# A change to a kernel

A Trainium2 kernel in raw Bass. Each change is traced through the code before it is run; then its result is given, and at the end why.

## The inputs

From the reference program:

~~~python
D_MODEL = 1024
BATCH = 1
SEQ = 512
DEPTH = 1
EPS = 1e-6
CONV_WIDTH = 4
N_BRANCHES = 3
GMLP_WIDTH = D_MODEL
GMLP_GROUPS = 8
GMLP_GROUP_DIM = GMLP_WIDTH // GMLP_GROUPS
GMLP_CHUNK = 128
LRU_WIDTH = D_MODEL
LRU_HEADS = 8
LRU_HEAD_DIM = LRU_WIDTH // LRU_HEADS
LRU_C = 8.0
SSD_WIDTH = D_MODEL
SSD_HEAD_DIM = 64
SSD_HEADS = SSD_WIDTH // SSD_HEAD_DIM
SSD_GROUPS = 4
SSD_HEADS_PER_GROUP = SSD_HEADS // SSD_GROUPS
SSD_STATE = 128
SSD_CHUNK = 128
SSD_CONV_DIM = SSD_WIDTH + 2 * SSD_GROUPS * SSD_STATE
MLP_HIDDEN = 4 * D_MODEL
GMLP_IN = 2 * GMLP_WIDTH
LRU_IN = 2 * LRU_WIDTH
SSD_IN = SSD_WIDTH + SSD_CONV_DIM + SSD_HEADS
GATE_IN = N_BRANCHES * D_MODEL
D_IN = GMLP_IN + LRU_IN + SSD_IN + GATE_IN
SPLIT_POINTS = (GMLP_IN,
                GMLP_IN + LRU_IN,
                GMLP_IN + LRU_IN + SSD_WIDTH,
                GMLP_IN + LRU_IN + SSD_WIDTH + SSD_CONV_DIM,
                GMLP_IN + LRU_IN + SSD_IN)
DEPTH_2 = 2
MEM_LEN = 256
D_FF = 2816
def setup_inputs(seed=0):
    out = dict(first_inputs(seed))
    for name, value in second_inputs(seed + 1).items():
        if name != "x":
            out[name + "_2"] = value
    return out
def setup_inputs(seed=0):
    import zlib
    import numpy as np
    out = dict(_drawn_inputs(seed))
    spreads = {}
    factors = {'lru_b_r': 5.982,
     'lru_b_i': 3.912,
     'ffn1_norm_2': 5.429,
     'mix_norm_2': 3.491,
     'conf_dw_b_2': 6.214,
     'conf_ln_g_2': 36.245,
     'conf_ln_b_2': 36.623,
     'xa_norm_2': 8.0,
     'mem_norm_2': 8.0,
     'ffn2_norm_2': 8.0,
     'final_norm_2': 32.283}
    for name, (base, spread) in spreads.items():
        noise = np.random.default_rng([zlib.crc32(name.encode()), seed]).standard_normal(out[name].shape)
        drawn = base * np.exp(spread * noise) if base else spread * noise
        out[name] = __import__('jax').numpy.asarray(drawn.astype(out[name].dtype))
    for name, factor in factors.items():
        out[name] = (out[name] * factor).astype(out[name].dtype)
    return out
~~~

## The kernel

This version passes the check below. Parts that the changes do not touch are left out, as marked.

~~~python
from contextlib import ExitStack
import numpy as np
import concourse.bass as bass
from concourse import mybir
P = 128
S = 512
D = 1024
KT = D // P
NB = S // P
MEM = 256
EPS = 1e-6
LN_EPS_2 = 1e-5
# ... lines 13 to 15 left out
HEADS2, IDXH = 8, 4
# ... lines 17 to 27 left out
BATCHES = [
# ... lines 29 to 33 left out
    [("ffn1_norm_2", 16), ("mix_norm_2", 16), ("xa_norm_2", 16), ("mem_norm_2", 16), ("ffn2_norm_2", 16)],
# ... lines 35 to 37 left out
for _b, _items in enumerate(BATCHES):
# ... lines 39 to 48 left out
for _l in range(2):
    for _i, _n in enumerate(FFN_PARTS):
        PHASES += [(f"f1u{_l}{_i}", _n, 8), (f"f1d{_l}{_i}", 4, _n)]
    PHASES += [(f"kidx{_l}", 1, 8), (f"qidx{_l}", 1, 8), (f"conv{_l}", 5, 8), (f"q{_l}", 2, 8), (f"k{_l}", 2, 8), (f"vv{_l}", 2, 8),
               (f"xk{_l}", 4, 8), (f"xv{_l}", 4, 8),
               (f"mwo{_l}", 4, 8), (f"xq{_l}", 4, 8), (f"xo{_l}", 4, 8)]
    for _i, _n in enumerate(FFN_PARTS):
        PHASES += [(f"f2u{_l}{_i}", _n, 8), (f"f2d{_l}{_i}", 4, _n)]
P0, NPAIR, KTS = {}, {}, {}
_at = 0
for _name, _n, _k in PHASES:
    P0[_name], NPAIR[_name], KTS[_name] = _at, _n, _k
# ... lines 61 to 65 left out
BY_TOKEN = [P0[f"{_n}{_l}"] + _i for _n in ("vv", "xv") for _l in range(2) for _i in range(NPAIR[f"{_n}{_l}"])]
# ... lines 67 to 109 left out
        self.sem, self.name, self.n = sem, name, 0
    def mark(self, *key):
        self.n += 1
        Signal.marks[self.name, key] = self.n
        return 1
    def at(self, *key):
        return Signal.marks.get((self.name, key), 1)
# ... lines 117 to 122 left out
def cut(t, i, n=S):
    if isinstance(i, int):
        return t[:, i * n:(i + 1) * n]
    return t[:, bass.ds(i * n, n)]
def build_program(nc, A, out):
    names = [n for n, _, _ in PHASES]
    last_pair = TOTAL - 1
    with ExitStack() as ctx:
# ... lines 131 to 157 left out
        arena_at = (nc.sbuf_base + 31) // 32 * 32
        arena = sb("arena", [P, size])
        mix_shape = [P, KT // 2, 4, HALF]
        key_shape = [P, KT, INDEX]
        key_hi = nc.alloc_sbuf_tensor_at("key_hi", key_shape, F32R, offset=arena_at + 14 * S * 4)
        key_lo = nc.alloc_sbuf_tensor_at("key_lo", key_shape, F32R, offset=arena_at + (14 * S + KT * INDEX) * 4)
# ... lines 164 to 169 stand in the diff
        def tmp(i, n=S):
            return temps[:, i * S:i * S + n]
        def at(off, *shape):
            n = int(np.prod(shape))
            assert off + n <= size, (off, shape, size)
            v = arena[:, off:off + n]
            if len(shape) == 1:
                return v
            dims = "abcd"[:len(shape)]
            return v.rearrange(f"p ({' '.join(dims)}) -> p {' '.join(dims)}", **dict(zip(dims[:-1], shape[:-1])))
# ... lines 180 to 187 left out
        s_mm, s_free = sem("s_panels_multiplied"), sem("s_pairs_evacuated")
# ... lines 189 to 194 left out
        full = signal("s_bank_full")
# ... lines 196 to 209 left out
        values_a, values_v = signal("s_memory_values_hi"), signal("s_memory_values_lo")
        xa_v, xa_a = signal("s_cross_vector"), signal("s_cross_act")
# ... lines 212 to 219 left out
        T = S
# ... lines 221 to 255 left out
        memn = arena[:, 0:8 * MEM]
# ... lines 257 to 281 left out
        mem_rstd = at(20 * T, MEM)
        xq = arena[:, 6 * T:14 * T]
        xk = arena[:, 14 * T:18 * T]
        xv = at(22 * T, 2, D)
        xp = [at(26 * T + i * MEM, MEM) for i in range(2)]
        xv_flat = arena[:, 22 * T:26 * T]
        def source(name, i):
            nk = KTS[name]
            l = int(name[-1]) if name[-1].isdigit() else 0
            def columns(W, c0, r0=0):
                v = W[r0:r0 + nk * P, bass.ds(c0, 256)].rearrange("(k p) n -> p k n", p=P)
                hk = nk // 2
                return [((slice(0, hk), slice(0, 256)), v[:, 0:hk, :]), ((slice(hk, nk), slice(0, 256)), v[:, hk:nk, :])]
            def two(W1, c1, W2, c2):
                return [((slice(0, 8), slice(0, P)), W1[:, bass.ds(c1, P)].rearrange("(k p) n -> p k n", p=P)),
                        ((slice(0, 8), slice(P, 256)), W2[:, bass.ds(c2, P)].rearrange("(k p) n -> p k n", p=P))]
# ... lines 298 to 310 left out
            if name == "dt":
                v = w_in[:, F_DT:F_DT + 16].rearrange("(k p) n -> p k n", p=P)
                return [((slice(a, a + 4), slice(0, 16)), v[:, a:a + 4, :]) for a in (0, 4)]
# ... lines 314 to 327 left out
            if n == "kidx":
                v = w2[:, 3072:3136].rearrange("(k p) n -> p k n", p=P)
                w = w2[:, 3136:3140].rearrange("(k p) n -> p k n", p=P)
                return [((slice(0, 8), slice(0, 64)), v), ((slice(0, 8), slice(64, INDEX)), w)]
# ... lines 332 to 334 left out
            W, c0 = {"mwo": ("w_out_2", 0), "xk": ("xa_wkv_2", 0), "xv": ("xa_wkv_2", D), "xq": ("xa_wq_2", 0),
                     "xo": ("xa_wo_2", 0)}[n]
# ... lines 337 to 339 left out
        steps = [(b, hh) for b in range(NB) for hh in range(HEADS2)]
# ... lines 341 to 352 left out
        last_selection = {i: n for n, i in enumerate((1, 5, 7, 9, 11, 13, 15, 17, 19), 7)}
# ... lines 354 to 373 left out
        adds = {x: a for a, x in enumerate(x for x in products if x[1])}
# ... lines 375 to 377 left out
        def side_of(name):
# ... lines 379 to 383 left out
            return 1 - int(name[-1]) if name[:-1] in ("xk", "xv", "mwo", "xq", "xo") else 0
        def normed_for(name):
            return (y_hi, y_lo) if side_of(name) else (xn_hi, xn_lo)
        def inner_of(name):
            return (xn_hi, xn_lo) if side_of(name) else (y_hi, y_lo)
        def norm_buffers(r):
            return (y_hi, y_lo) if 6 <= r <= 10 else (xn_hi, xn_lo)
        def rope_tile(key):
            kind_, t = key
# ... lines 393 to 398 stand in the diff
            return G[2 * (P0[f"xk{l}"] % 2) + k]
        def query_finished(i):
            return divmod((i + 3) // 2 + 2, 2) if -2 <= i <= 8 and i % 2 == 0 else None
        def att_p(s):
# ... lines 403 to 405 left out
        def kv_panel(l, p):
            name, i, k = ("xk", "xv")[p // 8] + str(l), p % 8 // 2, p % 2
# ... lines 408 to 455 left out
        def ssd_pe(pe, take, turn, panel_of_gb):
# ... lines 457 to 463 left out
            for g in range(4):
# ... lines 465 to 471 left out
                for c in range(NB):
                    cs = slice(c * P, (c + 1) * P)
# ... lines 474 to 484 left out
                for r in range(4):
# ... lines 486 to 491 left out
                    for c in range(NB):
                        cs = slice(c * P, (c + 1) * P)
                        m = pe.matmul(o[:, cs], xdt[:, c, 64 * r:64 * r + 64], head_m[r % 2][:, cs], start=True, stop=True)
                    m.then_inc(full.sem, full.mark("y", g, r))
                    if r % 2:
# ... lines 497 to 500 left out
                        for c in range(1, NB):
                            cs = slice(c * P, (c + 1) * P)
                            m = pe.matmul(carried[:, cs], st[:, c - 1, P * (r // 2):P * (r // 2) + P], ct[:, cs], start=True, stop=True)
                        m.then_inc(full.sem, full.mark("carried", g, r // 2))
        def dsa_pe(pe, l, take, turn, half_kv, rotate, part_of_mixed):
            other = 4 + 2 * (1 - P0[f"xk{l}"] % 2)
            score_in, turned_in, sums_in, out_in = (2, 3, other + 1), (other,), (0,), ((1,), (0,))
            def scores(s):
                b, hh = steps[s]
                w = (b + 1) * P
                if b == 0:
                    pe.wait_ge(rope_v.sem, rope_v.at("tile", l, "k", hh // 2))
                pair_banks = [take(("s", l, s + x), (dsa_v, ("s", l, s + x)), score_in) for x in range(2)]
                for x in range(2):
                    o = 64 * x
                    pe.matmul(pair_banks[x][:, 0:w], cut(qkv, hh // 2)[o:o + 64, b * P:(b + 1) * P],
                              cut(qkv, 4 + hh // 2)[o:o + 64, 0:w], start=True, stop=True)\
                      .then_inc(full.sem, full.mark("s", l, s + x))
# ... lines 519 to 526 left out
            for i in range(-3, len(steps)):
                if i == -1:
                    pe.wait_ge(s_free, P0[f"vv{l}"] + 2)
                if i % 2 and i + 3 < len(steps):
                    scores(i + 3)
# ... lines 532 to 559 left out
                part_of_mixed(l, k, (4, 5, 6, 7))
        def cross_pe(pe, l, take, turn, half_query, part_of_output):
            score_in, turned_in = (2, 3), (0, 1)
            first_other = 4 + 2 * (1 - P0[f"xo{l}"] % 2)
# ... lines 564 to 582 stand in the diff
                    part_of_output(l, 1, (2, 3))
                if i in head_at:
                    x = head_at[i]
                    pe.wait_ge(values_v.sem, values_v.at(l, 3))
                    pe.wait_ge(xa_v.sem, xa_v.at("pt", l, NB * x + NB - 1))
                    for d in range(2):
                        bank = take(("xo", l, x, d), (xa_v, ("lo", l, 2 * x + d)), out_in)
                        for t in range(2):
                            w = slice(t * D + (2 * x + d) * P, t * D + (2 * x + d + 1) * P)
                            for o, (a, low) in enumerate(((xv_hi, 0), (xv_hi, 1), (xv_lo, 0))):
                                m = pe.matmul(bank[:, :], a[:, w], xpt[:, x % 2, low, t, :], start=t == 0 and o == 0,
                                              stop=t == 1 and o == 2)
                        m.then_inc(full.sem, full.mark("xo", l, x, d))
                if i == 9:
                    scores(i + 3)
                if 0 <= i + 1 < len(cross_steps):
# ... lines 599 to 604 stand in the diff
        banks = {}
        @block.tensor
        def _(pe):
            banks.update(next=0, count=4, until=[None] * 8)
            def wide(on_):
                banks["count"] = 8 if on_ else 4
                if not on_:
                    for b in range(4, 8):
                        if banks["until"][b] is not None:
                            s_, k_ = banks["until"][b]
                            pe.wait_ge(s_.sem, s_.at(*k_))
                        banks["until"][b] = None
            def take(key, until, among=None):
# ... lines 618 to 623 left out
                if banks["until"][b] is not None:
                    s_, k_ = banks["until"][b]
                    pe.wait_ge(s_.sem, s_.at(*k_))
# ... lines 627 to 629 left out
            def sum_parts(bank, what):
                for t, part in enumerate(parts_of_sum(what)):
                    m = pe.matmul(bank[:, :], ones_r[:, :], part, start=t == 0, stop=t == 1)
                return m
            def turn(key, blocks, until, among=None):
                bank, m = take(key, until, among), None
                for o, src in enumerate(blocks):
# ... lines 637 to 639 left out
            def panel(k, bank, hi, lo, tiles, n, ready=None):
                m = None
                for kt in tiles:
                    if ready:
                        ready(k, kt)
                    for t, (a, b) in enumerate(((w_hi, hi), (w_hi, lo), (w_lo, hi))):
# ... lines 646 to 650 left out
            def pair(name, i, n, q, first, second, width, ready=None, after=None):
                if not isinstance(n, int) or n >= 2:
                    pe.wait_ge(s_free, n - 1)
                for k, (hi, lo) in enumerate((first, second)):
# ... lines 655 to 665 left out
            def blocks(name):
                nk, (hi, lo) = KTS[name], inner_of(name)
                late = (P0[name] - 1) % 2
                def product(i, m, bank, tiles, start):
                    j, ins = 7 * i + m, None
                    w_h, w_l = slot(w_hi, j, nk), slot(w_lo, j, nk)
                    for p in tiles:
# ... lines 673 to 683 left out
                        for t, (a, b) in enumerate(((w_h, b_h), (w_h, b_l), (w_l, b_h))):
# ... lines 685 to 753 left out
            for kt in range(KT):
                pe.wait_ge(norm_v.sem, norm_v.at("lo", 0, kt))
                for t, (a, b) in enumerate(((w_hi, n_hi), (w_hi, n_lo), (w_lo, n_hi))):
# ... lines 757 to 851 left out
            def half_query(l, x):
                i, k, n = x // 4, x % 4 // 2, P0[f"xq{l}"] + x // 4
                if x % 2 == 0:
# ... lines 855 to 858 left out
                    elif k == 0:
                        pe.wait_ge(xa_v.sem, xa_v.at("q", l, i - 1))
# ... lines 861 to 889 left out
            def part_of_output(l, k, tiles):
                n = P0[f"xo{l}"]
                if tiles[0] == 0:
                    if k == 0:
                        pe.wait_ge(xa_v.sem, xa_v.at("q", l, 3))
# ... lines 895 to 898 left out
                for kt in tiles:
                    pe.wait_ge(xa_v.sem, xa_v.at("lo", l, kt))
# ... lines 901 to 966 left out
            def values(l):
                hi, lo = normed_for(f"vv{l}")
                for i in range(2):
                    n = P0[f"vv{l}"] + i
                    pe.wait_ge(s_free, n - 1)
                    for k in range(2):
                        pe.wait_ge(s_wlo, 2 * n + k + 1)
                        for b in range(NB):
                            bank = G[2 * (n % 2) + b // 2][:, 256 * (b % 2):256 * (b % 2) + 256]
                            for kt in range(4 * k, 4 * k + 4):
                                x = slice(kt * S + b * P, kt * S + (b + 1) * P)
                                w = slice(kt % 4 * 256, kt % 4 * 256 + 256)
                                for t, (a, c) in enumerate(((hi, w_hi), (hi, w_lo), (lo, w_hi))):
# ... lines 980 to 1006 left out
            for l in range(2):
                def ffn(f, r):
                    for part in range(3):
# ... lines 1010 to 1016 left out
                        gemm(f"{f}d{l}{part}", inner_of(f"{f}d{l}{part}"), ready=y_ready(BASE[f"{f}d{l}{part}"][2], FFN_PARTS[part]),
# ... lines 1018 to 1026 left out
                for kt in range(KT):
                    pe.wait_ge(norm_v.sem, norm_v.at("lo", r + 1, kt))
                    for t, (a, b) in enumerate(((key_hi, hi), (key_hi, lo), (key_lo, hi))):
# ... lines 1030 to 1038 left out
                for i in range(1, 4):
                    n = P0[f"mwo{l}"] + i
                    pair(f"mwo{l}", i, n, n % 2, inner_of(f"mwo{l}"), inner_of(f"mwo{l}"), S)
# ... lines 1042 to 1045 left out
                pe.wait_ge(s_free, P0[f"xq{l}"])
                cross_pe(pe, l, take, turn, half_query, part_of_output)
                wide(False)
                for i in range(1, 4):
                    n = P0[f"xo{l}"] + i
                    pair(f"xo{l}", i, n, n % 2, inner_of(f"xo{l}"), inner_of(f"xo{l}"), S)
# ... lines 1052 to 1064 left out
        def ssd_act(act, link, after_panel_of_gb):
            for g in range(4):
# ... lines 1067 to 1071 left out
                def exponentials(r):
# ... lines 1073 to 1078 left out
                    part = slice(64 * (r % 2), 64 * (r % 2) + 64)
# ... lines 1080 to 1111 left out
        def mem_hi(act, l, j):
            act.activation(cut(normed_for(f"xk{l}")[0], j)[:, 0:MEM], cut(memn, j, MEM), ACT.Copy, scale=col("mem_norm_2", 8 * l + j))\
               .then_inc(norm_a.sem, norm_a.mark("mem_hi", l, j))
        def dsa_act(act, l, prep, product):
            mixed_, _ = inner_of(f"mwo{l}")
            def kv_out(p):
                name, i, k, n = kv_panel(l, p)
                if name[1] == "v":
                    if i == 0:
                        act.wait_ge(conv_a.sem, conv_a.at("product", l, *products[-1]))
                    act.activation(xv[:, :, i * 256:(i + 1) * 256], kv_bank(l, i % 2)[:, :].rearrange("p (t f) -> p t f", t=2),
                                   ACT.Copy).then_inc(s_free, 1)
                    return
                ins = act.activation(cut(xk, 2 * i + k, MEM), kv_bank(l, k)[:, 0:MEM], ACT.Copy)
# ... lines 1126 to 1181 left out
            return y_[:, 4 * S:8 * S].rearrange("p (t q) -> p t q", t=4)[:, :, b * P:(b + 1) * P]
        def out_bank(l, b):
            return B[BANK.get(("ot", l, b), 0)][:, :].rearrange("p (t q) -> p t q", t=4)
        def out_hi(act, l, b):
# ... lines 1186 to 1191 stand in the diff
                    act.wait_ge(xa_v.sem, xa_v.at("inverse", l, s))
                    act.activation(xp[s % 2], xp[s % 2], ACT.Copy, scale=small[:, 156 + s % 2:157 + s % 2])\
                       .then_inc(xa_a.sem, xa_a.mark("p", l, s))
                s = i + 2
                if s < len(cross_steps):
                    act.wait_ge(xa_v.sem, xa_v.at("neg", l, s))
                    if s >= 2:
                        act.wait_ge(full.sem, full.at("xp", l, s - 2))
                    act.activation(xp[s % 2], B[BANK.get(("xs", l, s), 0)][:, 0:MEM], ACT.Exp, scale=1.0 / 16.0,
                                   bias=small[:, 152 + s % 2:153 + s % 2],
                                   accum_out=small[:, 154 + s % 2:155 + s % 2]).then_inc(xa_a.sem, xa_a.mark("exp", l, s))
                if query_finished(i):
# ... lines 1204 to 1209 stand in the diff
                    act.wait_ge(full.sem, full.at("xp", l, s))
                    if b == 0 and x >= 2:
                        act.wait_ge(full.sem, full.at("xo", l, x - 2, 1))
                    act.activation(xpt[:, x % 2, 0, :, b * P:(b + 1) * P],
                                   B[BANK.get(("xp", l, s), 0)][:, 0:MEM].rearrange("p (t q) -> p t q", t=2), ACT.Copy)\
                       .then_inc(xa_a.sem, xa_a.mark("pt", l, s))
                if i in head_at:
                    x = head_at[i]
                    for d in range(2):
                        act.wait_ge(full.sem, full.at("xo", l, x, d))
                        act.activation(cut(inner_of(f"xo{l}")[0], 2 * x + d), B[BANK.get(("xo", l, x, d), 0)][:, :], ACT.Copy)\
                           .then_inc(xa_a.sem, xa_a.mark("hi", l, 2 * x + d))
        @block.scalar
        def _(act):
# ... lines 1224 to 1303 left out
            def swiglu(name, r=None, more=None):
                def body(i, n, q, landed):
                    down = BEFORE_BLOCKED.get(name)
                    last = down and i == NPAIR[name] - 1
                    if last:
# ... lines 1309 to 1318 left out
                        act.activation(cut(inner_of(name)[0], i), tmp(2 + q), ACT.Copy).then_inc(s_yh, 1)
# ... lines 1320 to 1332 left out
                    act.activation(cut(inner_of(name)[0], i), tmp(2 + q), ACT.Copy).then_inc(s_yh, 1)
# ... lines 1334 to 1356 left out
            def next_half_hi(name, x):
                n = P0[name] + 4
                k, half = x // 2, slice(4 * (x % 2), 4 * (x % 2) + 4)
# ... lines 1360 to 1418 left out
                    act.wait_ge(norm_v.sem, norm_v.at("summed", r, j - 2))
                act.activation(tmp(j % 2) if j else stat[:, :], cut(h, j), ACT.Square)\
                   .then_inc(norm_a.sem, norm_a.mark("square", r, j))
            def values_hi(l, c):
# ... lines 1423 to 1428 stand in the diff
                        act.wait_ge(norm_v.sem, norm_v.at("h", r, 2 * i))
                    else:
                        act.wait_ge(s_free, n + 1)
                    norm_tile(r, 2 * i + k, gain, g0)
                    if more_of:
                        more_of(2 * i + k)
                only_prep(name, more)
                if r < 14:
                    act.wait_ge(norm_v.sem, norm_v.at("summed", r, KT - 1))
                    sum_hi(act, "norm", stat[:, :], r)
                if r == 2:
                    act.wait_ge(norm_v.sem, norm_v.at("summed", 4, KT - 1))
                    sum_hi(act, "both", tmp(4), 4)
# ... lines 1442 to 1683 left out
            follow("wo", 1, "norm_mlp_g")
# ... lines 1685 to 1688 left out
            follow("down3", 2, "both_gains", 0, gained_square)
            def memory(i):
# ... lines 1691 to 1693 left out
                if i == 3:
                    root(3, MEM)
# ... lines 1696 to 1700 left out
            for l in range(2):
                def ffn(f, r):
                    for part in range(3):
# ... lines 1704 to 1706 left out
                        elif (f, l) == ("f1", 0) or f == "f1":
                            follow(f"{f}d{l}{part}", r + 1, "mix_norm_2", 8 * l)
                        elif l == 0:
                            follow(f"{f}d{l}{part}", 9, "ffn1_norm_2", 8)
                        else:
                            follow(f"{f}d{l}{part}", 14, more_of=gained)
# ... lines 1713 to 1715 left out
                for p, (name, i, k) in enumerate(mix):
                    n = P0[f"{name}{l}"] + i
                    prep(n, n % 2, LANDED[n + 1], k)
                    if p == 0:
                        for x, m in enumerate((ident, rot)):
# ... lines 1721 to 1756 left out
                                           scale=IDX_SCALE).then_inc(dsa_a.sem, dsa_a.mark("idx", l, b, x))
                    if p >= first_products:
                        n0 = (p - first_products) * PRODUCTS_EACH
                        for x in products[n0:n0 + PRODUCTS_EACH]:
                            tap_product(act, l, *x)
# ... lines 1762 to 1767 stand in the diff
                cross_act(act, l, prep)
                follow(f"xo{l}", r + 3, "ffn2_norm_2", 8 * l)
                ffn("f2", r + 3)
# ... lines 1771 to 1841 left out
        def sum_lo(dve, lo_of, what, value, *key):
            hi, lo = parts_of_sum(what)
            dve.wait_ge(sum_hi_a.sem, sum_hi_a.at(what, *key))
            lo_of(lo, value, hi).then_inc(sum_lo_v.sem, sum_lo_v.mark(what, *key))
# ... lines 1846 to 1889 left out
        def mem_lo(dve, l, j):
            hi, lo = normed_for(f"xk{l}")
            dve.wait_ge(norm_a.sem, norm_a.at("mem_hi", l, j))
            dve.scalar_tensor_tensor(cut(lo, j)[:, 0:MEM], cut(memn, j, MEM), col("mem_norm_2", 8 * l + j),
                                     cut(hi, j)[:, 0:MEM].bitcast(F32), ALU.mult, ALU.subtract)\
               .then_inc(norm_v.sem, norm_v.mark("mem_lo", l, j))
        def dsa_dve(dve, link, l, lo_of, prep_lo):
            mixed_ = inner_of(f"mwo{l}")
# ... lines 1898 to 1919 left out
            def out_tok(b):
                c = 8 * (b % 2)
                dve.wait_ge(full.sem, full.at("o", l, b, HEADS2 - 1))
                dve.wait_ge(dsa_a.sem, dsa_a.at("exp", l, 8 * b + HEADS2 - 1))
# ... lines 1924 to 1930 left out
            def out_lo(b):
                dve.wait_ge(split_a.sem, split_a.at("dsa", l, b))
                lo_of(block_of(mixed_[1], b), out_bank(l, b), block_of(mixed_[0], b)).then_inc(split_v.sem, split_v.mark("dsa", l, b))
            def conv_lo():
                for k in range(2):
                    dve.wait_ge(conv_a.sem, conv_a.at("hi", l, k))
                    lo_of(cut(mixed_[1], k), cv[k], cut(mixed_[0], k)).then_inc(conv_v.sem, conv_v.mark("lo", l, k))
            for i in range(-3, len(steps)):
# ... lines 1939 to 1949 left out
                if p is not None:
                    name, _, k, n = kv_panel(l, p)
                    prep_lo(n, n % 2, k)
# ... lines 1953 to 1956 left out
                if i == short_step + 1:
                    for k in range(2):
                        dve.wait_ge(conv_a.sem, conv_a.at("hi", l, 2 + k))
                        lo_of(cut(mixed_[1], 2 + k), tmp(2 + k), cut(mixed_[0], 2 + k)).then_inc(conv_v.sem, conv_v.mark("short_lo", l, k))
# ... lines 1961 to 1969 left out
                if i == root_step + 1:
                    for k in range(2):
                        dve.tensor_tensor(cv[k], cv[k], stat[:, :], ALU.mult).then_inc(conv_v.sem, conv_v.mark("ln", l, k))
# ... lines 1973 to 1978 stand in the diff
                dve.wait_ge(xa_a.sem, xa_a.at("pt", l, s))
                lo_of(lo, B[BANK.get(("xp", l, s), 0)][:, 0:MEM].rearrange("p (t q) -> p t q", t=2), hi)\
                    .then_inc(xa_v.sem, xa_v.mark("pt", l, s))
            def maximum(s):
                m = small[:, 168 + s % 2:169 + s % 2]
                dve.wait_ge(full.sem, full.at("xs", l, s))
                link(dve.tensor_reduce(m, B[BANK.get(("xs", l, s), 0)][:, 0:MEM], AX.X, ALU.max))
                dve.tensor_scalar(small[:, 152 + s % 2:153 + s % 2], m, -1.0 / 16.0, None, ALU.mult)\
                   .then_inc(xa_v.sem, xa_v.mark("neg", l, s))
            for i in range(-2, len(cross_steps)):
                s = i + 1
                if 0 <= s < len(cross_steps):
                    dve.wait_ge(xa_a.sem, xa_a.at("exp", l, s))
                    dve.reciprocal(small[:, 156 + s % 2:157 + s % 2], small[:, 154 + s % 2:155 + s % 2])\
                       .then_inc(xa_v.sem, xa_v.mark("inverse", l, s))
                if i + 2 < len(cross_steps):
                    maximum(i + 2)
                if query_finished(i):
                    x, k = query_finished(i)
                    n = P0[f"xq{l}"] + x
                    if x == 3:
                        query(l, x, k)
                    prep_lo(n, n % 2, k)
                    if x < 3:
# ... lines 2003 to 2008 stand in the diff
                        dve.wait_ge(xa_a.sem, xa_a.at("hi", l, 2 * x + d))
                        lo_of(cut(inner_of(f"xo{l}")[1], 2 * x + d), B[BANK.get(("xo", l, x, d), 0)][:, :],
                              cut(inner_of(f"xo{l}")[0], 2 * x + d))\
                            .then_inc(xa_v.sem, xa_v.mark("lo", l, 2 * x + d))
        @block.vector
        def _(dve):
# ... lines 2015 to 2029 left out
            def prep_lo(n, q, k):
                if isinstance(n, int) and n + 1 > last_pair:
                    return
                if isinstance(n, int) and n + 1 in ONE_PANEL and k == 1:
                    return
                if isinstance(n, int) and n + 1 in ONE_PANEL:
                    dve.wait_ge(s_whi, 2 * n + 4)
                    dve.tensor_tensor(key_lo[:, :, :], raw[:, 1 - q, :, 0:INDEX], key_hi[:, :, :].bitcast(F32),
                                      ALU.subtract).then_inc(s_wlo, 2)
                    return
                dve.wait_ge(s_whi, 2 * n + (k + 3))
                if isinstance(n, int):
                    dve.tensor_tensor(weights_part(w_lo, n + 1, k), raw_part(n + 1, k),
                                      weights_part(w_hi, n + 1, k).bitcast(F32), ALU.subtract).then_inc(s_wlo, 1)
                else:
                    dve.tensor_tensor(w_lo[:, k], raw[:, 1 - q, :, k * P:(k + 1) * P], w_hi[:, k].bitcast(F32), ALU.subtract)\
                       .then_inc(s_wlo, 1)
            def only_prep(name, extra=None):
                def body(i, n, q, landed):
                    for k in range(2):
                        prep_lo(n, q, k)
# ... lines 2051 to 2055 left out
            def lo_of(dst, value, hi):
                return dve.tensor_tensor(dst, value, hi.bitcast(F32), ALU.subtract)
# ... lines 2058 to 2068 left out
            def operand_lo(name, i, m):
# ... lines 2070 to 2074 left out
                ins = lo_of(slot(w_lo, j, nk), operand(n, m, nk), slot(w_hi, j, nk))
# ... lines 2076 to 2079 left out
            def next_half_lo(name, x):
                n = P0[name] + 4
                k, half = x // 2, slice(4 * (x % 2), 4 * (x % 2) + 4)
# ... lines 2083 to 2086 left out
                ins = lo_of(w_lo[:, k, half, :], raw[:, n % 2, half, k * P:(k + 1) * P], w_hi[:, k, half, :])
# ... lines 2088 to 2100 left out
            def mix_lo(name, p, kind_, values):
                dve.wait_ge(mix_a.sem, mix_a.at(name, p, kind_))
                lo_of(m_lo[:, p, kind_, :], values[kind_], m_hi[:, p, kind_, :]).then_inc(mix_lo_v.sem, mix_lo_v.mark(name, p, kind_))
# ... lines 2104 to 2173 left out
            def residual(name, scale=1.0, more=None):
                def body(i, n, q, landed):
                    for k in range(2):
# ... lines 2177 to 2183 left out
                        prep_lo(n, q, k)
# ... lines 2185 to 2187 left out
            def follow(name, scale, r, gain=None, g0=0, more_of=None):
                def body(i, n, q, landed):
                    for k in range(2):
                        if k == 0:
                            dve.wait_ge(s_free, n)
                        product(n, k)
                        j = 2 * i + k
                        ins = dve.scalar_tensor_tensor(cut(h, j), G[2 * q + k][:, :], scale, cut(h, j), ALU.mult, ALU.add)
                        if k == 1:
                            ins.then_inc(s_free, 1)
                        else:
                            ins.then_inc(norm_v.sem, norm_v.mark("h", r, j))
                        prep_lo(n, q, k)
                        if k == 1:
                            dve.wait_ge(s_free, n + 1)
                        norm_tile(r, j, gain, g0)
                        if more_of:
                            more_of(j)
                loop_pairs(dve, name, body, unroll=True)
                if r < 14:
                    sum_lo(dve, lo_of, "norm", stat[:, :], r)
                if r == 2:
                    sum_lo(dve, lo_of, "both", tmp(4), 4)
# ... lines 2211 to 2229 left out
            def squared_relu(name, r=None):
                def body(i, n, q, landed):
# ... lines 2232 to 2234 left out
                    def low(k):
                        dve.wait_ge(s_yh, 2 * i + (BASE[name][1] + k + 1))
                        lo_of(cut(y_lo, 2 * i + k), tmp(4 + k), cut(y_hi, 2 * i + k)).then_inc(s_yl, 1)
# ... lines 2238 to 2300 left out
            def swiglu(name, r=None, more=None):
                def body(i, n, q, landed):
# ... lines 2303 to 2309 left out
                    if last:
# ... lines 2311 to 2330 left out
                        lo_of(cut(inner_of(name)[1], i), odd, cut(inner_of(name)[0], i)).then_inc(s_yl, 1)
# ... lines 2332 to 2355 left out
                    lo_of(cut(inner_of(name)[1], i), tmp(2 + q), cut(inner_of(name)[0], i)).then_inc(s_yl, 1)
# ... lines 2357 to 2498 left out
            def mixed_lo(g):
                dve.wait_ge(gmlp_a.sem, gmlp_a.at("hi", g))
                lo_of(cut(b_lo, g), tmp(4 + g % 2), cut(b_hi, g)).then_inc(gmlp_v.sem, gmlp_v.mark("lo", g))
# ... lines 2502 to 2588 left out
            def lru_lo(j):
                dve.wait_ge(lru_a.sem, lru_a.at("hi", j))
                lo_of(cut(b_lo, j), cut(lru_y, j), cut(b_hi, j)).then_inc(lru_v.sem, lru_v.mark("lo", j))
# ... lines 2592 to 2622 left out
            for i in range(NPAIR["xbc"]):
                n = P0["xbc"] + i
                q = n % 2
                for k in range(2):
                    j = 2 * i + k
                    prep_lo(n, q, k)
# ... lines 2629 to 2644 left out
            def after_panel_of_gb(p):
                i, k = p // 2, p % 2
                n = P0["gb"] + i
                prep_lo(n, n % 2, k)
# ... lines 2649 to 2662 left out
            def group_norm(g):
# ... lines 2664 to 2667 left out
                for k in range(2):
                    j = 2 * g + k
                    dve.wait_ge(z_a.sem, z_a.at("hi", j))
                    lo_of(cut(b_lo, j), tmp(4 + k), cut(b_hi, j)).then_inc(z_v.sem, z_v.mark("lo", j))
            for i in range(NPAIR["z"]):
                n = P0["z"] + i
                q = n % 2
                for k in range(2):
                    prep_lo(n, q, k)
# ... lines 2677 to 2688 left out
            for i in range(NPAIR["cgate"]):
                n = P0["cgate"] + i
                for k in range(2):
                    prep_lo(n, n % 2, k)
# ... lines 2693 to 2699 left out
            for i in range(NPAIR["cmix"]):
                n = P0["cmix"] + i
                q = n % 2
                for k in range(2):
# ... lines 2704 to 2713 left out
                    prep_lo(n, q, k)
                    dve.wait_ge(split_a.sem, split_a.at("merged", j))
                    lo_of(cut(y_lo, j), cut(merged, j), cut(y_hi, j)).then_inc(split_v.sem, split_v.mark("merged", j))
            follow("wo", 1.0, 1, "norm_mlp_g")
# ... lines 2718 to 2721 left out
            follow("down3", 1.0, 2, "both_gains", 0, gained_square)
            def memory(i):
                if i == 0:
                    for j in range(0, KT, 2):
                        dve.wait_ge(full.sem, full.at("mem", j))
                        dve.tensor_copy(mem_t[:, j * MEM:(j + 2) * MEM], B[BANK.get(("mem", j), 0)][:, :])\
                           .then_inc(turn_v.sem, turn_v.mark("mem", j))
                if i == 2:
                    dve.wait_ge(turn_v.sem, turn_v.at("mem", 6))
                    dve.wait_ge(norm_a.sem, norm_a.at("square", 3))
                    for half in (4 * MEM, 2 * MEM):
                        link(dve.tensor_tensor(mem_squares[:, 0:half], mem_squares[:, 0:half], mem_squares[:, half:2 * half], ALU.add))
                    dve.tensor_tensor(stat[:, 0:MEM], mem_squares[:, 0:MEM], mem_squares[:, MEM:2 * MEM], ALU.add)\
                       .then_inc(norm_v.sem, norm_v.mark("summed", 3, KT - 1))
                if i == 3:
                    norm_var(3, MEM)
                if i == 4:
                    norm_rstd(3, MEM, mem_rstd)
                if i in (5, 6):
                    half = slice(4 * (i - 5) * MEM, 4 * (i - 4) * MEM)
                    link(dve.tensor_tensor(memn[:, half].rearrange("p (j m) -> p j m", j=KT // 2),
                                           mem_t[:, half].rearrange("p (j m) -> p j m", j=KT // 2),
                                           mem_rstd[:, None, :].to_broadcast([P, KT // 2, MEM]), ALU.mult))
# ... lines 2745 to 2759 left out
            for l in range(2):
                def ffn(f, r):
                    for part in range(3):
# ... lines 2763 to 2767 left out
                        elif f == "f1":
                            follow(f"{f}d{l}{part}", 0.5, r + 1, "mix_norm_2", 8 * l)
                        elif l == 0:
                            follow(f"{f}d{l}{part}", 0.5, 9, "ffn1_norm_2", 8)
                        else:
                            follow(f"{f}d{l}{part}", 0.5, 14)
# ... lines 2774 to 2780 left out
                for p, (name, i, k) in enumerate(mix):
# ... lines 2782 to 2784 left out
                    prep_lo(n, q, k)
# ... lines 2786 to 2832 left out
                        index_scores(dve, link, l, *index_heads[p])
                    for key in rotations.get(p, ()):
                        rope(dve, link, l, key, rope_part)
                    if p in selections:
                        select(dve, link, *selections[p])
                dsa_dve(dve, link, l, lo_of, prep_lo)
                def values_lo(j):
                    if 2 <= j < 6:
                        dve.wait_ge(values_a.sem, values_a.at(l, j - 2))
                        lo_of(cut(xv_lo, j - 2), cut(xv_flat, j - 2), cut(xv_hi, j - 2))\
                            .then_inc(values_v.sem, values_v.mark(l, j - 2))
                follow(f"mwo{l}", 1.0, r + 2, "xa_norm_2", 8 * l, values_lo)
                def query(l, x, k):
                    n = P0[f"xq{l}"] + x
                    if k == 0:
                        dve.wait_ge(s_free, n)
                    product(n, k)
                    ins = dve.tensor_tensor(cut(xq, 2 * x + k), (query_bank(l, k) if x else B[2 + k])[:, :], rstd[:, :], ALU.mult)
                    if k:
                        ins.then_inc(s_free, 1)
# ... lines 2853 to 2864 stand in the diff
            dve.wait_ge(full.sem, full.at("norm", 14))
            dve.tensor_scalar(x_sums, B[BANK.get(("norm", 14), 0)][:, 0:NB], 1.0 / D, EPS, ALU.mult, ALU.add)\
               .then_inc(norm_v.sem, norm_v.mark("var", 14))
            dve.wait_ge(norm_a.sem, norm_a.at("std", 14))
# ... lines 2869 to 2879 left out
        def _(pool):
# ... lines 2881 to 2888 left out
            for g, w in enumerate(("lru_w_r", "lru_w_i")):
# ... lines 2890 to 2903 left out
            for l in range(2):
                for (kind_, t, k), a in adds.items():
# ... lines 2906 to 2909 left out
                    for x in range(2):
                        part = slice(x * S // 2, (x + 1) * S // 2)
# ... lines 2912 to 2931 left out
NAMES = ["x", "norm_mix_g", "w_in", "b_gate", "gmlp_ln_g", "gmlp_ln_b", "gmlp_w_s", "gmlp_b_s", "lru_conv_w", "lru_conv_b",
# ... lines 2933 to 2936 left out
         "conf_ln_b_2", "sc_dw_2", "w_out_2", "xa_norm_2", "mem_norm_2", "xa_wq_2", "xa_wkv_2", "xa_wo_2",
# ... lines 2938 to 2954 left out
~~~

## The check

Each version is built for the chip and then run in the instruction-level simulator with its race detector on. The run must end, and the outputs must be finite and agree with the reference within bounds. A version can fail by a data race, a semaphore race, a deadlock, NaN or inf, wrong values, a read of memory that it has not written, or a refusal by the build. The simulator fills memory that was never written with NaN and refuses most reads of bytes that still belong to an earlier tile.

## Change 1, to the kernel above

~~~diff
--- before.py
+++ after.py
@@ -164,6 +164,8 @@
         xv_hi = nc.alloc_sbuf_tensor_at("xv_hi", [P, 2 * D], F32R, offset=arena_at + 18 * S * 4)
         xv_lo = nc.alloc_sbuf_tensor_at("xv_lo", [P, 2 * D], F32R, offset=arena_at + 22 * S * 4)
         xpt = nc.alloc_sbuf_tensor_at("xpt", [P, 2, 2, 2, S], F32R, offset=arena_at + 27 * S * 4)
+        xq_lo = nc.alloc_sbuf_tensor_at("xq_lo", [P, 8 * S], F32R, offset=arena_at + 6 * S * 4)
+        xk_lo = nc.alloc_sbuf_tensor_at("xk_lo", [P, 4 * S], F32R, offset=arena_at + 14 * S * 4)
         temps_r = nc.alloc_sbuf_tensor_at("temps_r", [P, 6 * S], F32R, offset=temps_at)
         m_hi = nc.alloc_sbuf_tensor_at("m_hi", mix_shape, F32R, offset=arena_at + 21 * S * 4)
         m_lo = nc.alloc_sbuf_tensor_at("m_lo", mix_shape, F32R, offset=arena_at + 29 * S * 4)
@@ -393,6 +395,10 @@
             return {"q": lambda: cut(qkv, t), "k": lambda: cut(qkv, 4 + t), "qi": lambda: cut(qi, t), "ki": lambda: ki}[kind_]()
         cross_steps = [(x, b) for x in range(4) for b in range(NB)]
         head_at = {3: 0, 9: 1, 12: 2, 15: 3}
+        def query_hi(l, x, d):
+            return cut(inner_of(f"xo{l}")[d], 4 + x % 2)
+        def key_chunk_hi(l, c):
+            return cut(inner_of(f"xo{l}")[c % 2], 6 + c // 2)
         def query_bank(l, k):
             return G[2 * (P0[f"xo{l}"] % 2) + k]
         def kv_bank(l, k):
@@ -564,19 +570,26 @@
             out_in = (first_other, first_other + 1)
             def scores(s):
                 x, b = cross_steps[s]
+                if s == 0:
+                    pe.wait_ge(values_v.sem, values_v.at(l, "keys", 3))
                 if b == 0:
-                    pe.wait_ge(s_free, P0[f"xq{l}"] + x + 1)
+                    pe.wait_ge(xa_v.sem, xa_v.at("query_lo", l, x, 1))
                 bank = take(("xs", l, s), (xa_a, ("exp", l, s)), score_in)
                 for d in range(2):
-                    m = pe.matmul(bank[:, 0:MEM], cut(xq, 2 * x + d)[:, b * P:(b + 1) * P], cut(xk, 2 * x + d, MEM),
-                                  start=d == 0, stop=d == 1)
+                    of_block = slice(b * P, (b + 1) * P)
+                    q_hi, q_lo = query_hi(l, x, d)[:, of_block], cut(xq_lo, 2 * x + d)[:, of_block]
+                    k_hi, k_lo = key_chunk_hi(l, x)[:, d * MEM:(d + 1) * MEM], cut(xk_lo, 2 * x + d, MEM)
+                    for o, (q_, k_) in enumerate(((q_hi, k_hi), (q_hi, k_lo), (q_lo, k_hi))):
+                        m = pe.matmul(bank[:, 0:MEM], q_, k_, start=d == 0 and o == 0, stop=d == 1 and o == 2)
                 m.then_inc(full.sem, full.mark("xs", l, s))
             for i in range(-3, len(cross_steps)):
                 if i + 3 < 12:
                     half_query(l, i + 7)
                 for k, kt in {10: ((0, 0),), 11: ((0, 1), (0, 2)), 13: ((0, 3), (1, 0)), 14: ((0, 4), (1, 1))}.get(i, ()):
                     part_of_output(l, k, (kt,))
-                if i + 3 < len(cross_steps) and i != 9:
+                if i + 3 < len(cross_steps) and i not in (-3, 1, 5, 9):
+                    if i == -2:
+                        scores(0)
                     scores(i + 3)
                 if i == len(cross_steps) - 1:
                     part_of_output(l, 0, (5,))
@@ -599,6 +612,8 @@
                     pe.wait_ge(xa_a.sem, xa_a.at("p", l, i + 1))
                     turn(("xp", l, i + 1), [xp[(i + 1) % 2][:, t * P:(t + 1) * P] for t in range(2)],
                          (xa_v, ("pt", l, i + 1)), turned_in)
+                if i in (1, 5):
+                    scores(i + 3)
             part_of_output(l, 1, (4, 5))
             part_of_output(l, 0, (6, 7))
             part_of_output(l, 1, (6, 7))
@@ -1186,6 +1201,15 @@
             act.wait_ge(full.sem, full.at("ot", l, b))
             act.activation(block_of(inner_of(f"mwo{l}")[0], b), out_bank(l, b), ACT.Copy).then_inc(split_a.sem, split_a.mark("dsa", l, b))
         def cross_act(act, l, prep):
+            def queries_hi(x, d):
+                if d:
+                    act.wait_ge(s_free, P0[f"xq{l}"] + x + 1)
+                else:
+                    act.wait_ge(xa_v.sem, xa_v.at("q", l, x))
+                act.activation(query_hi(l, x, d), cut(xq, 2 * x + d), ACT.Copy)\
+                   .then_inc(xa_a.sem, xa_a.mark("query_hi", l, x, d))
+            for d in range(2):
+                queries_hi(0, d)
             for i in range(-2, len(cross_steps)):
                 s = i + 1
                 if 0 <= s < len(cross_steps):
@@ -1204,6 +1228,7 @@
                     x, k = query_finished(i)
                     n = P0[f"xq{l}"] + x
                     prep(n, n % 2, LANDED[n + 1], k)
+                    queries_hi(x, k)
                 s = i + 1
                 if 0 <= s < len(cross_steps):
                     x, b = cross_steps[s]
@@ -1423,6 +1448,10 @@
                 act.wait_ge(s_free, P0[f"xv{l}"] + 4)
                 act.wait_ge(full.sem, full.at("o", l, NB - 1, HEADS2 - 1))
                 act.activation(cut(xv_hi, c), cut(xv_flat, c), ACT.Copy).then_inc(values_a.sem, values_a.mark(l, c))
+            def keys_hi(l):
+                act.wait_ge(s_free, P0[f"xq{l}"])
+                for c in range(4):
+                    act.activation(key_chunk_hi(l, c), cut(xk, c), ACT.Copy).then_inc(values_a.sem, values_a.mark(l, "keys", c))
             def follow(name, r, gain=None, g0=0, more_of=None):
                 def more(i, k, n):
                     if k == 0:
@@ -1762,6 +1791,7 @@
                 dsa_act(act, l, prep, product)
                 follow(f"mwo{l}", r + 2, "xa_norm_2", 8 * l, lambda j: values_hi(l, j - 2) if 2 <= j < 6 else None)
                 n = P0[f"xq{l}"]
+                keys_hi(l)
                 prep(n, n % 2, LANDED[n + 1], 0)
                 root(r + 2)
                 prep(n, n % 2, LANDED[n + 1], 1)
@@ -1973,6 +2003,12 @@
             out_tok(NB - 1)
             out_lo(NB - 1)
         def cross_dve(dve, link, l, lo_of, prep_lo, query):
+            def queries_lo(x, d):
+                dve.wait_ge(xa_a.sem, xa_a.at("query_hi", l, x, d))
+                lo_of(cut(xq_lo, 2 * x + d), cut(xq, 2 * x + d), query_hi(l, x, d)).then_inc(xa_v.sem, xa_v.mark("query_lo", l, x, d))
+            for d in range(2):
+                queries_lo(0, d)
+            prep_lo(P0[f"xq{l}"], P0[f"xq{l}"] % 2, 1)
             def turned_lo(s):
                 x, b = cross_steps[s]
                 hi, lo = (xpt[:, x % 2, low, :, b * P:(b + 1) * P] for low in range(2))
@@ -2003,6 +2039,8 @@
                         query(l, x, k)
                 if 0 <= i + 1 < len(cross_steps):
                     turned_lo(i + 1)
+                if query_finished(i):
+                    queries_lo(*query_finished(i))
                 if i in head_at:
                     x = head_at[i]
                     for d in range(2):
@@ -2853,12 +2891,14 @@
                     else:
                         ins.then_inc(xa_v.sem, xa_v.mark("q", l, x))
                 n = P0[f"xq{l}"]
+                for c in range(4):
+                    dve.wait_ge(values_a.sem, values_a.at(l, "keys", c))
+                    lo_of(cut(xk_lo, c), cut(xk, c), key_chunk_hi(l, c)).then_inc(values_v.sem, values_v.mark(l, "keys", c))
                 norm_var(r + 2)
                 prep_lo(n, n % 2, 0)
                 norm_rstd(r + 2)
                 for k in range(2):
                     query(l, 0, k)
-                prep_lo(n, n % 2, 1)
                 cross_dve(dve, link, l, lo_of, prep_lo, query)
                 follow(f"xo{l}", 1.0, r + 3, "ffn2_norm_2", 8 * l)
                 ffn("f2", r + 3)
~~~

### Trace

1. Hunks in order.
- Allocation: `xq_lo` (F32R, 8·S at arena offset 6·S) and `xk_lo` (4·S at 14·S) alias `xq = arena[:, 6T:14T]` and `xk = arena[:, 14T:18T]`.
- Helpers: `query_hi(l,x,d)` is chunk 4+x%2 of `inner_of(xo)[d]`; `key_chunk_hi(l,c)` is chunk 6+c//2 of `inner_of(xo)[c%2]`.
- `cross_pe`: `scores` waits on "keys" and "query_lo" instead of `s_free`, with three products per d. scores(0) moves to i=-2, scores(4) and scores(8) to the end of i=1 and i=5.
- `cross_act`: `queries_hi` before the loop (x=0) and after each `prep`.
- ACT `keys_hi`: defined, and called after `follow(mwo)`.
- `cross_dve`: `queries_lo`, and `prep_lo(xq,1)` moved in after `queries_lo(0,·)`.
- DVE keys split before `norm_var`.

2. Are the aliases exact? `xk` is 8 chunks of MEM=256, so 2048 = 4·S columns, and `cut(xk,c)` at width 512 covers chunks 2c and 2c+1. `key_chunk_hi(l,x)[:, d*MEM:...]` is therefore chunk 2x+d, matching `cut(xk_lo, 2*x+d, MEM)`. The four key chunks use (inner[0],6), (inner[1],6), (inner[0],7), (inner[1],7), all distinct. `lo_of(cut(xq_lo,j), cut(xq,j), hi)` is in place at identical addresses with equal element size, so each element is read before it is replaced. `xq_lo` ends at 14T, `xk_lo` at 18T where `xv_hi` begins. No overlap.

3. Are the operands legal? All six score matmuls take F32R for both operands; inputs and outputs of the ACT copies and DVE subtractions are SBUF, full partitions. Output is 256 fp32 columns in one bank, start only at d=0,o=0, stop at d=1,o=2. The three products hi·hi, hi·lo, lo·hi are the split used elsewhere. Sound.

4. Keys: is `inner_of(xo)` free when `keys_hi` writes chunks 6 and 7? `side_of` gives mwo, xq and xo the same side, so mwo's matmuls read these bytes. `act.wait_ge(s_free, P0["xq"])` covers all four mwo pairs, which precede xq (xq comes right after mwo in PHASES). The xa norm writes the other pair: for xq at l=0 `normed_for` gives y and inner is xn; at l=1 the reverse. So the norm output read by xq is untouched.

5. Is `xk` visible to ACT itself? ACT wrote it in `kv_out`. Same-queue order alone would not be a completion claim. The wait on `s_free` at P0[xq] sits far past the xk pairs' evacuations; the exact increment on each xk panel is in left-out lines, but the former PE read of xk rested on the same semaphore count. The DVE overwrites xk only after `values_a.at(l,"keys",c)`, i.e. after ACT read it. PE waits `values_v.at(l,"keys",3)`; single engine increments each signal, in trace order, after the values' marks. Ordered.

6. Query x=0: DVE `query(l,0,0)` increments "q", `query(l,0,1)` increments `s_free`. ACT waits "q" (l,0), then `s_free` ≥ P0[xq]+1. DVE waits "query_hi". PE waits "query_lo"(l,0,1), issued after (l,0,0) on the same counter, so both are covered.

7. What did the removed `s_free` wait cover besides xq? Query 0 sits in `B[2+k]`, and scores use banks 2,3. query_lo(0,1) follows query_hi(0,1), which follows `s_free`, which follows the evacuation of both banks. The half-query banks for k=1 may also have leaned on it (lines 855 to 858 are left out). scores(4), now at the end of PE i=1, waits query_lo(1,1), which implies P0[xq]+2 through ACT; half_query(10), the first k=1 write of pair 2, is at i=3. scores(8) at the end of i=5 precedes half_query(14) at i=7. scores(12) at i=9 precedes `part_of_output` at i=10. Nothing is lost.

8. Reuse of query_hi slots. `query_finished`: i=-2→(1,0), 0→(1,1), 2→(2,0), 4→(2,1), 6→(3,0), 8→(3,1). At i=2 ACT overwrites chunk 4 of inner[0], read by scores 0..3. Earlier in that trip ACT waits "neg" 4 (s=i+2=4), which DVE sets after full "xs" 4; the TensorE page says matmuls complete in program order, so 0..3 are done. DVE's queries_lo(0,·) read precedes scores(0). At i=6 x=3 overwrites chunk 5, read by scores 4..7; ACT has waited "neg" 8. That gives the ordering for (2,1) at i=4 and (3,1) at i=8 too.

9. Do head outputs clobber live hi parts? Head 2 at i=12 writes chunks 4,5 of both buffers, and x=3's queries live in chunk 5 for scores 12..15. PE at i=12 issues scores(15) first, then head 2's matmuls. ACT waits full "xo"(2,d), hence scores(15) finished; DVE's lo waits ACT's hi. Head 3 at i=15 writes the keys' chunks 6,7 after all scores. Heads 0,1 write chunks 0..3, where no query or key lives. `part_of_output` waits "lo" per kt. This close packing holds.

10. Could the new waits make a cycle? Start: PE i=-3 does half_query(4), no score; i=-2 half_query(5), then scores(0), scores(1). DVE's pre-loop needs only query 0 and ACT's pre-loop copies. The moved `prep_lo(xq,1)` is needed by half_query(6) at i=-1, and its ACT `prep(...,1)` stands before `cross_act`. s_wlo order stays xq0, xq1, then pair 1.
ACT i=-2: exp(0) needs neg(0), needs scores(0); then prep, then queries_hi(1,0) needs "q"(l,1), DVE i=-2 after maximum(0) and the product of half_query(5). Progresses.

11. Trip i=0/1: DVE i=0 does inverse(1), maximum(2), prep_lo, query(1,1) (half_query(7), PE i=0), turned_lo(1), queries_lo(1,1). ACT i=0: p(1), exp(2), prep, queries_hi(1,1), pt(1) needing xp(1), turned by PE at i=0. PE i=1: half_query(8), turn xp(2) needing p(2) from ACT i=1 and inverse(2) from DVE i=1; then scores(4), whose need was met at DVE i=0. Had scores(4) stayed at the top of i=1 it still would only need i=0 work. maximum(4) is DVE i=2. No cycle.

12. Trip i=5: scores(8) after xp(6) needs query_lo(2,1), DVE i=4, with half_query(11) at PE i=4. Trip i=9: scores(12) after head 1 needs query_lo(3,1), DVE i=8, with half_query(15) at PE i=8. For x=3, DVE queries before prep_lo; ACT preps then copies; no mutual wait. Scores run 0,1,...,15, each once, so bank alternation in 2,3 stands, and each `take` from scores(2) on waits an exp from two steps back (scores(5) at i=2 needs exp(3), ACT i=1).

13. End of layer: the index weights `key_hi` at 14·S share `xk_lo`'s place, but the next kidx comes after xo and the f2 and f1 phases, long past the last score. No new semaphore is made.

14. Weighing: no fault found. The riskiest access is ACT's overwrite of the query slots at i=2 and i=6, closed by `act.wait_ge(xa_v.sem, xa_v.at("neg", l, s))`; then head 2 over chunk 5, closed by the wait on full "xo". Residual risk lies in left-out waits of half_query and kv_out. Forecast: the version passes.

Verdict before the run: it passes the check (chance of passing: 87 in 100).

### Result

The version passed the check.

## Why change 1 passed

A near version failed with a data race:

~~~text
RaceCondition: Single-core race (core 0)
WRITE(xpt_53) without proper synchronization with prior op READ(xk_hi_56) which is PE instruction #8632, but this WRITE is only synchronized with PE instructions through #8619.
Prior Instruction I-11882 :  PE Matmult wait:S[s_cross_act]>=20 out=[dt.float32@B3_set:[[512, 128], [1, 256]]] in=[dt.float32r@xk_hi_56_set+512:[[2048, 128], [1, 256]], dt.float32r@xn_hi_set+2944:[[4096, 128], [1, 128]]] start_tensor_calc=True stop_tensor_calc=False tile_size=(128, 128) tile_position=(0, 0) 
[cut]
~~~

From that version to this one (the hunks that bear on the fault; 3 others are left out):

~~~diff
--- before.py
+++ after.py
@@ -167,5 +167,4 @@
         xq_lo = nc.alloc_sbuf_tensor_at("xq_lo", [P, 8 * S], F32R, offset=arena_at + 6 * S * 4)
         xk_lo = nc.alloc_sbuf_tensor_at("xk_lo", [P, 4 * S], F32R, offset=arena_at + 14 * S * 4)
-        xk_hi = nc.alloc_sbuf_tensor_at("xk_hi", [P, 4 * S], F32R, offset=arena_at + 31 * S * 4)
         temps_r = nc.alloc_sbuf_tensor_at("temps_r", [P, 6 * S], F32R, offset=temps_at)
         m_hi = nc.alloc_sbuf_tensor_at("m_hi", mix_shape, F32R, offset=arena_at + 21 * S * 4)
@@ -397,7 +396,8 @@
         cross_steps = [(x, b) for x in range(4) for b in range(NB)]
         head_at = {3: 0, 9: 1, 12: 2, 15: 3}
-        KEYS_AT = {0: 0, 1: 1, 6: 2, 7: 3}
         def query_hi(l, x, d):
-            return cut(inner_of(f"xo{l}")[d], 4 + x)
+            return cut(inner_of(f"xo{l}")[d], 4 + x % 2)
+        def key_chunk_hi(l, c):
+            return cut(inner_of(f"xo{l}")[c % 2], 6 + c // 2)
         def query_bank(l, k):
             return G[2 * (P0[f"xo{l}"] % 2) + k]
@@ -579,5 +579,5 @@
                     of_block = slice(b * P, (b + 1) * P)
                     q_hi, q_lo = query_hi(l, x, d)[:, of_block], cut(xq_lo, 2 * x + d)[:, of_block]
-                    k_hi, k_lo = cut(xk_hi, 2 * x + d, MEM), cut(xk_lo, 2 * x + d, MEM)
+                    k_hi, k_lo = key_chunk_hi(l, x)[:, d * MEM:(d + 1) * MEM], cut(xk_lo, 2 * x + d, MEM)
                     for o, (q_, k_) in enumerate(((q_hi, k_hi), (q_hi, k_lo), (q_lo, k_hi))):
                         m = pe.matmul(bank[:, 0:MEM], q_, k_, start=d == 0 and o == 0, stop=d == 1 and o == 2)
@@ -1449,13 +1449,8 @@
                 act.wait_ge(full.sem, full.at("o", l, NB - 1, HEADS2 - 1))
                 act.activation(cut(xv_hi, c), cut(xv_flat, c), ACT.Copy).then_inc(values_a.sem, values_a.mark(l, c))
-            def keys_hi(l, c):
-                act.wait_ge(s_free, P0[f"xv{l}"] + 4)
-                act.wait_ge(full.sem, full.at("o", l, NB - 1, HEADS2 - 1))
-                act.activation(cut(xk_hi, c), cut(xk, c), ACT.Copy).then_inc(values_a.sem, values_a.mark(l, "keys", c))
-            def keys_or_values_hi(l, j):
-                if j in KEYS_AT:
-                    keys_hi(l, KEYS_AT[j])
-                else:
-                    values_hi(l, j - 2)
+            def keys_hi(l):
+                act.wait_ge(s_free, P0[f"xq{l}"])
+                for c in range(4):
+                    act.activation(key_chunk_hi(l, c), cut(xk, c), ACT.Copy).then_inc(values_a.sem, values_a.mark(l, "keys", c))
             def follow(name, r, gain=None, g0=0, more_of=None):
                 def more(i, k, n):
~~~

The weak place is where the high halves of the keys live until scores(15). The passing version puts them in chunks 6 and 7 of `inner_of(f"xo{l}")[c % 2]`. After `keys_hi`, only head 3 writes those chunks, at i=15, after waiting `full.at("xo", l, x, d)`, whose matmuls PE issues after every score. The Trainium skill's TensorE page states that matmuls complete in program order.

The near version put `xk_hi` at 31·S, 4·S wide. `xpt` starts at 27·S and holds 2·2·2·S columns, so `xpt[:, 1]` is exactly 31·S to 35·S: the keys. The prior read in the message starts at +512, key chunk 2 (x=1, d=0), with the query at 2944 = 5·512 + 3·128, block 3: scores(7). The writer is cut off; likely the "pt" copy of step 4, which waits only for `full.at("xp", l, s)`, turned at i=3, while PE issues scores(7) at i=4. That fits "only synchronized with PE instructions through #8619" against #8632.

The rule comes from the code's offsets and the message: aliased bytes may be rewritten by another engine only after their last read is waited on. Ordering scores(7) alone would not suffice, since scores 8 to 15 still need key chunks 4 to 7, which the low halves that `turned_lo` writes for x=1 destroy. The chip effect is not run.

The trace in hindsight. Step 9 decided it: no head writes the keys' chunks before head 3. Step 2 kept the new low halves inside the old `xq` and `xk`, clear of `xpt`.

Step 5 holds in "rested on the same semaphore count": the removed PE wait was `P0[f"xq{l}"] + x + 1`, but PE also waits for `P0[f"xq{l}"]` just before `cross_pe`, the count that `keys_hi` waits for. That count covers the xk pairs, which come before mwo.

Steps 5 and 7 leaned on left-out lines of `kv_out` and `half_query`. The pass settles those doubts for the simulator only.

To carry over. When a change adds a tensor at a fixed arena offset or parks data in reused chunks, add up its range against every aliasing tensor, and find the wait that puts the next writer after the last reader.
